# Transformer step with recurrent, sliding-window and memory attention, gated merge, feed-forward

A Trainium2 kernel in Tile, and a series of changes to it. Each change is traced through the code, then its result is given.

The kernel normalises the input and the memory, splits operands into high and low parts, and forms each linear product from three matmuls (`mm3`). A recurrent phase and then an attention phase run as Python generators whose PE instructions are interleaved with the weight products of the `big` PSUM pool. In the attention phase `manual_schedule(engines=MANUAL)` keeps PE in program order, while the framework places the other engines and inserts every semaphore. Scores and transposes go through `sm` tiles, prompt outputs through `acc` and sample outputs through `accs`; together with `big` these fill the eight PSUM banks. The branches are merged with gates, then projected, and passed through a convolutional feed-forward layer.

## The inputs

The reference program's inputs, by name, type and shape:

~~~text
x_prompt: float32 [1, 256, 2048]
x_sample: float32 [8, 8, 2048]
cache_swa_k: float32 [8, 128, 4, 64]
cache_swa_v: float32 [8, 128, 4, 64]
cache_mem_k: float32 [8, 256, 4, 128]
cache_mem_v: float32 [8, 256, 4, 128]
state_rwkv_shift: float32 [8, 2560]
state_rwkv_wkv: float32 [8, 12, 64, 64]
state_ffn_conv: float32 [8, 2, 5632]
mem_prompt: float32 [1, 256, 2048]
g_pre_mix: float32 [2048]
w_in: float32 [2048, 10496]
mu_rwkv: float32 [2560]
w_decay_up: float32 [64, 768]
w0_decay: float32 [768]
w_a_up: float32 [64, 768]
a0: float32 [768]
w_gate_up: float32 [128, 768]
k_k: float32 [768]
k_a: float32 [768]
r_k: float32 [12, 64]
ln_x_w: float32 [768]
ln_x_b: float32 [768]
swa_sinks: float32 [12]
g_mem: float32 [2048]
w_mem_kv: float32 [2048, 1024]
w_br_rwkv: float32 [768, 2048]
w_br_swa: float32 [768, 2048]
w_br_mem: float32 [512, 2048]
w_o: float32 [2048, 2048]
g_post_mix: float32 [2048]
g_pre_ffn: float32 [2048]
w_ffn_up: float32 [2048, 11264]
conv_w: float32 [3, 5632]
conv_b: float32 [5632]
w_ffn_down: float32 [5632, 2048]
g_post_ffn: float32 [2048]
~~~

## The kernel

This version passes the check below. Parts that the changes do not touch are left out, as marked.

~~~python
from collections import deque
from contextlib import ExitStack
import math
import concourse.bass as bass
import concourse.tile as tile
from concourse import mybir
from concourse._compat import with_exitstack
F32 = mybir.dt.float32
F32R = mybir.dt.float32r
AF = mybir.ActivationFunctionType
ALU = mybir.AluOpType
AX = mybir.AxisListType
PSUM = bass.MemoryType.PSUM
T = 320
TP = 256
TS = 64
C2 = 0.5 * math.exp(-0.5)
NEG = -1.0e30
WPRI = 2000
FILL = (3, 2, 3, 2, 2, 2)
MANUAL = {mybir.EngineType.PE}
MAN2 = {mybir.EngineType.PE, mybir.EngineType.Activation, mybir.EngineType.DVE, mybir.EngineType.Pool}
LA_DMA, LA_SPLIT = 4, 2
HOP = 1.2
HV = (0, 1) * 8
TAIL = ((0, 1, 0), (11, 1, 1), (1, 2, 0), (3, 2, 0), (12, 1, 1), (5, 2, 0), (13, 1, 1), (7, 2, 0), (14, 1, 1), (9, 2, 0), (15, 1, 1))
E0 = 9.0
KKN, TRN_V, PRE = 3.2, 3.6, 4.8
NRM = (4, 3, 2)
UPQ = 7
RST = 2.5
SLV = 2.4
NI_LAT = 6.0
BLK_LAT = 6.0
IT_LAT = 8.0
SOFT = 3.5
SSOFT2, TRN2 = 9.0, 3.6
TRN = 2.0
O_MQ, O_LORA, O_RW, O_G0, O_K, O_V, O_Q, O_G1, O_G2 = 0, 4, 6, 24, 40, 42, 44, 50, 66
CONST_COLS = dict(ident=128, bones=128, ones=1, rmask=320, tmask=64, tmask_s=64, smask=4)
PARAM_COLS = dict(g_pre=16, g_mem=16, g_post_mix=16, g_pre_ffn=16, g_post_ffn=16, mu=20, w0=6, a0=6,
                  kk=6, ka=6, rk=6, lnw=6, lnb=6, cw0=44, cw1=44, cw2=44, cb=44)
def _offsets(cols):
    out, o = {}, 0
    for n, c in cols.items():
        out[n] = slice(o, o + c)
        o += c
    return out, o
COFF, NCONST = _offsets(CONST_COLS)
POFF, NPARAM = _offsets(PARAM_COLS)
@with_exitstack
def tile_hybrid_step(ctx: ExitStack, tc: tile.TileContext, i, o):
    nc = tc.nc
    V, A, G, PE = nc.vector, nc.scalar, nc.gpsimd, nc.tensor
    const = ctx.enter_context(tc.tile_pool(name="const", bufs=1, side="left"))
    wraw = ctx.enter_context(tc.tile_pool(name="wraw", bufs=3, side="left"))
    whl = ctx.enter_context(tc.tile_pool(name="whl", bufs=3, side="left"))
    bigs = ctx.enter_context(ExitStack())
    big = bigs.enter_context(tc.tile_pool(name="big", bufs=2, space=PSUM))
    cst = const.tile([128, NCONST], F32, name="cst")
    prm = const.tile([128, NPARAM], F32, name="prm")
    C = {n: cst[:, s] for n, s in COFF.items()}
    P = {n: prm[:, s] for n, s in POFF.items()}
    def col(name, j=0):
        s = POFF[name]
        return prm[:, s.start + j:s.start + j + 1]
    wpri = [1]
    def wchunk(src, n, raw=None, pin=False, hl=None):
        with tc.high_priority(offset=wpri[0]):
            if raw is None:
                raw = wraw.tile([128, 1024], F32, tag="raw", name="raw")[:, :n]
# ... lines 72 to 74 left out
            if hl is None:
                h = whl.tile([128, 1024], F32R, tag="wh", name="wh")[:, :n]
                l = whl.tile([128, 1024], F32R, tag="wl", name="wl")[:, :n]
# ... lines 78 to 82 left out
    def mm3(ps, h, l, xh, xl, start, stop):
        PE.matmul(ps, h, xh, start=start, stop=False)
        PE.matmul(ps, h, xl, start=False, stop=False)
        PE.matmul(ps, l, xh, start=False, stop=stop)
    def linear(src, nk, xs, n=T):
        nonlocal big
        ps = big.tile([128, 512], F32, tag="big", name="bigps")[:, :n]
        k = 0
        while k < nk:
            m = min(8, nk - k)
            h, l = wchunk(src[:, k * 128:(k + m) * 128], m * 128)
            for j in range(m):
                xh, xl = xs(k + j)
                mm3(ps, h[:, j * 128:(j + 1) * 128], l[:, j * 128:(j + 1) * 128], xh, xl, k + j == 0, k + j == nk - 1)
            k += m
        return ps
    mhalf = const.tile([128, 8], F32, name="mhalf")
    G.memset(mhalf, -0.5)
    TB = ((0, 0, 128), (128, 0, 128), (192, 64, 128))
    def rstd(psum, pool, sq, nh, scale=None, add=None, tbs=TB, pin=False, ex=None):
        n = nh * len(tbs)
        pst = psum.tile([128, 512], F32, tag="sm", name="sm")
# ... lines 105 to 111 left out
        v = pool.tile([128, 8], F32, tag="rsv", name="rsv")[:, :n]
        V.tensor_scalar(out=v, in0=pst[:, 0:n], scalar1=scale, scalar2=add, op0=ALU.mult, op1=ALU.add)
        r = pool.tile([128, 8], F32, tag="rsr", name="rsr")[:, :n]
# ... lines 115 to 119 left out
    def spread(psum, ex, nh, tbs=TB):
        ps = psum.tile([128, 512], F32, tag="sm", name="sm")
        n = 0
        for j, (_, c0, c1) in enumerate(tbs):
            lhs = ex[:, j:j + 1].to_broadcast([128, 128]) if nh == 1 else ex[:, j, :]
            PE.matmul(ps[:, n:n + c1 - c0], lhs, C["ident"][:, c0:c1], start=True, stop=True)
            n += c1 - c0
        return ps[:, :n]
    def split(h, l, src):
        A.copy(out=h, in_=src)
        V.tensor_sub(out=l, in0=src, in1=h.bitcast(F32))
    nc.sync.dma_start(out=prm, in_=i["param"])
    xst = ctx.enter_context(ExitStack())
    xp = xst.enter_context(tc.tile_pool(name="xp", bufs=1, side="left"))
    XH = xp.tile([128, 16, T], F32R, name="XH")
    XL = xp.tile([128, 16, T], F32R, name="XL")
    ph1 = ctx.enter_context(ExitStack())
    ap = ph1.enter_context(tc.tile_pool(name="ap", bufs=1, side="left"))
    mkT = ap.tile([128, 4, 256], F32, tag="mkT", name="mkT")
    mv = ap.tile([128, 2, 512], F32, tag="mv", name="mv")
    QKV = ap.tile([128, 10, T], F32, tag="QKV", name="QKV")
    MQ = ap.tile([128, 4, T], F32, tag="MQ", name="MQ")
    xs = lambda k: (XH[:, k, :], XL[:, k, :])
    with tc.tile_pool(name="st", bufs=1, side="right") as st, tc.tile_pool(name="st2", bufs=3, side="right") as st2, \
            tc.tile_pool(name="psk", bufs=4, space=PSUM) as pskp, tc.tile_pool(name="smp0", bufs=2, space=PSUM) as smp, \
            tc.manual_schedule(engines=MAN2):
        MH = st.tile([128, 16, 256], F32R, name="MH")
        ML = st.tile([128, 16, 256], F32R, name="ML")
        xf = st.tile([128, 16, T], F32, name="xf")
        macc = st.tile([128, 2, 256], F32, name="macc")
        xacc = st.tile([128, 2, T], F32, name="xacc")
        psk = [pskp.tile([128, 512], F32, tag="psk", name="psk")[:, :256] for _ in range(4)]
        psv = [big.tile([128, 512], F32, tag="big", name="bigps") for _ in range(2)]
        QF = QKV.rearrange("p m t -> p (m t)")
        spare = [QF[:, q * 1024:q * 1024 + 1024] for q in range(3)]
        def load(dst, src):
            tc.keep_in_program_order(nc.sync.dma_start(out=dst, in_=src))
            return dst
        def raw(q):
            return spare[q // 2] if q < 6 and q % 2 else wraw.tile([128, 1024], F32, tag="raw", name="raw")
        def halves(r, n):
            h = whl.tile([128, 1024], F32R, tag="wh", name="wh")[:, :n]
            l = whl.tile([128, 1024], F32R, tag="wl", name="wl")[:, :n]
            A.copy(out=h, in_=r)
            return h, l
        KR = [(0, 1), (1, 1)] + [(k, 2) for k in range(2, 16, 2)]
        nq = [0]
        def kload(k0, kn):
            m2 = load(st2.tile([128, 2, 256], F32, tag="m2", name="m2", bufs=4)[:, :kn], i["memT"][:, k0:k0 + kn, :])
            r = raw(nq[0])[:, :512 * kn]
            nq[0] += 1
            load(r.rearrange("p (m c) -> p m c", m=4), i["wmk"][:, :, 128 * k0:128 * (k0 + kn)].rearrange("m p c -> p m c"))
            return m2, r
        def kprep(k0, kn, m2, r):
            h, l = halves(r, 512 * kn)
            for j in range(kn):
                k = k0 + j
                if k % 2 and k > 1:
                    A.activation(out=MH[:, k, :], in_=m2[:, j], func=AF.Copy, scale=col("g_mem", k))
                else:
                    V.tensor_scalar(out=MH[:, k, :], in0=m2[:, j], scalar1=col("g_mem", k), scalar2=None, op0=ALU.mult)
            sq = st2.tile([128, 2, 256], F32, tag="msq", name="msq", bufs=2)[:, :kn]
            A.activation(out=sq, in_=m2, func=AF.Square)
            for j in range(kn):
                V.scalar_tensor_tensor(out=ML[:, k0 + j, :], in0=m2[:, j], scalar=col("g_mem", k0 + j),
                                       in1=MH[:, k0 + j, :].bitcast(F32), op0=ALU.mult, op1=ALU.subtract)
            V.tensor_sub(out=l, in0=r, in1=h.bitcast(F32))
            for j in range(kn):
                ac = macc[:, (k0 + j) % 2]
                if k0 + j < 2:
                    G.tensor_copy(out=ac, in_=sq[:, j])
                else:
                    G.tensor_add(out=ac, in0=ac, in1=sq[:, j])
            for j in range(kn):
                k = k0 + j
                for m in range(4):
                    js = slice((m * kn + j) * 128, (m * kn + j + 1) * 128)
                    mm3(psk[m], h[:, js], l[:, js], MH[:, k, :], ML[:, k, :], k == 0, k == 15)
        def xload(g):
            load(xf[:, 4 * g:4 * g + 4, :], i["xT"][:, 4 * g:4 * g + 4, :])
        def xsquare(g):
            sq = st2.tile([128, 4, T], F32, tag="xsq", name="xsq", bufs=2)
            A.activation(out=sq, in_=xf[:, 4 * g:4 * g + 4, :], func=AF.Square)
            if g == 0:
                G.tensor_add(out=xacc, in0=sq[:, 0:2], in1=sq[:, 2:4])
            else:
                V.tensor_add(out=xacc, in0=xacc, in1=sq[:, 0:2])
                V.tensor_add(out=xacc, in0=xacc, in1=sq[:, 2:4])
        def vmm(c, half=(0, 1)):
            h, l = vw[c]
            for j in half:
                k = 2 * c + j
                hh, ll = h[:, j * 512:(j + 1) * 512], l[:, j * 512:(j + 1) * 512]
                for tb in range(2):
                    xh, xl = MH[:, k, tb * 128:(tb + 1) * 128], ML[:, k, tb * 128:(tb + 1) * 128]
                    PE.matmul(psv[tb], xh, hh, start=k == 0, stop=False)
                    PE.matmul(psv[tb], xh, ll, start=False, stop=False)
                    PE.matmul(psv[tb], xl, hh, start=False, stop=k == 15)
        def normed(k):
            t = st2.tile([128, T], F32, tag="xn", name="xn")
            V.scalar_tensor_tensor(out=t, in0=xf[:, k, :], scalar=col("g_pre", k), in1=SX, op0=ALU.mult, op1=ALU.mult)
            A.copy(out=XH[:, k, :], in_=t)
            G.tensor_sub(out=XL[:, k, :], in0=t, in1=XH[:, k, :].bitcast(F32))
        ld = [kload(*KR[q]) for q in range(3)]
        for q in range(9):
            if q + 3 < 9:
                ld.append(kload(*KR[q + 3]))
                if q == 3:
                    load(cst, i["const"])
            kprep(*KR[q], *ld[q])
        vr, vw = [], []
        def vload(c):
            vr.append(load(spare[c // 2] if c % 2 and c < 6 else wraw.tile([128, 1024], F32, tag="raw", name="raw"), i["wmv"][c]))
        def vprep(c):
            h, l = halves(vr[c], 1024)
            V.tensor_sub(out=l, in0=vr[c], in1=h.bitcast(F32))
            vw.append((h, l))
        for g in range(4):
            vload(g)
# ... lines 239 to 243 left out
        vmm(0)
        smt = rstd(smp, st2, [macc[:, 0], macc[:, 1]], 1, scale=1.0 / 2048, add=1e-6, tbs=TB[:2])
        vload(4)
        vprep(2)
        xsquare(2)
        vmm(1)
        SM = st.tile([128, 256], F32, name="SM")
        SX = st.tile([128, T], F32, name="SX")
        sm = spread(smp, smt, 1, tbs=TB[:2])
        xsquare(3)
        A.copy(out=SM, in_=sm)
        vload(5)
        vprep(3)
        vmm(2)
        xr = rstd(smp, st, [xacc[:, 0, :], xacc[:, 1, :]], 1, scale=1.0 / 2048, add=1e-6)
        vload(6)
        vprep(4)
        vmm(3, (0,))
        sx = spread(smp, xr, 1)
        vload(7)
        vprep(5)
        A.copy(out=SX, in_=sx)
# ... lines 266 to 285 left out
    orpool = orp.enter_context(tc.tile_pool(name="orp", bufs=1, side="right"))
    ORH = orpool.tile([128, 6, T], F32R, name="ORH")
    ORL = orpool.tile([128, 6, T], F32R, name="ORL")
    def chunks(ap):
        return ap.rearrange("p (c t) -> p c t", t=32)
    jobs, threads = deque(), []
    clock = [0.0]
    def push(src, nk, xsel, done, ready=None):
        ch = [[src[:, k * 128:min(k + 8, nk) * 128], min(8, nk - k), None, None] for k in range(0, nk, 8)]
        jobs.append(dict(nk=nk, xs=xsel, done=done, ready=ready, ch=ch, k=0, ps=None))
    def prefetch():
# ... lines 297 to 302 left out
        with tc.high_priority(offset=wpri[0]):
            for c in upcoming[:LA_DMA + 1]:
                if c[2] is None:
                    c[2] = wraw.tile([128, 1024], F32, tag="raw", name="raw")[:, :c[1] * 128]
                    nc.sync.dma_start(out=c[2], in_=c[0])
            for c in upcoming[:LA_SPLIT + 1]:
                if c[3] is None:
                    h = whl.tile([128, 1024], F32R, tag="wh", name="wh")[:, :c[1] * 128]
                    l = whl.tile([128, 1024], F32R, tag="wl", name="wl")[:, :c[1] * 128]
# ... lines 312 to 314 left out
    def step():
# ... lines 316 to 321 left out
        if j["ps"] is None:
            j["ps"] = big.tile([128, 512], F32, tag="big", name="bigps")[:, :T]
# ... lines 324 to 332 left out
    def spawn(gen):
        threads.append([gen, clock[0], None])
# ... lines 335 to 356 left out
    with tc.tile_pool(name="rws", bufs=1, side="right") as rws, tc.tile_pool(name="rwp", bufs=2, side="right") as rwp, \
            tc.tile_pool(name="rwm", bufs=2, side="right") as rwm, tc.tile_pool(name="rw1", bufs=1, side="right") as rw1, \
            tc.tile_pool(name="dsc", bufs=2, space=bass.MemoryType.DRAM) as dsc, \
            tc.tile_pool(name="pea", bufs=2, space=PSUM) as pea, tc.tile_pool(name="pch", bufs=2, space=PSUM) as pch, \
            tc.tile_pool(name="pso", bufs=1, space=PSUM) as psop, tc.tile_pool(name="psb", bufs=1, space=PSUM) as psbp, \
            tc.manual_schedule(engines=MANUAL):
        rwt = est.enter_context(tc.tile_pool(name="rwt", bufs=6, side="left"))
        lw = rws.tile([128, 2, 768], F32, name="lw")
        nc.gpsimd.dma_start(out=lw, in_=i["lora"])
        shs = rws.tile([128, 20, 8], F32, name="shs")
        nc.gpsimd.dma_start(out=shs, in_=i["shift"])
        shout = rws.tile([128, 20, 9], F32, name="shout")
        hw = rws.tile([128, 38], F32, name="hw")
# ... lines 370 to 373 left out
        hka = rws.tile([128, 6], F32, name="hka")
        V.tensor_scalar(out=hka, in0=P["ka"], scalar1=0.5, scalar2=None, op0=ALU.mult)
        rcst = rws.tile([128, 448], F32, name="rcst")
        nc.gpsimd.dma_start(out=rcst, in_=i["rinit"])
        E = rcst[:, 0:192].rearrange("p (i t) -> p i t", t=32)
        DI = rcst[:, 192:448].rearrange("p (b i t) -> p b i t", i=8, t=8)
        lora = [rws.tile([128, T], F32, name=f"lora{j}") for j in range(2)]
        its = [rws.tile([128, 5, 64], F32, name=f"IT{j}") for j in range(2)]
        for j in range(2):
            G.memset(its[j], 0.0)
        AB = rws.tile([128, 7, 128], F32, name="AB")
        G.memset(AB, 0.0)
        PTz = rws.tile([128, 2, 64], F32, name="PTz")
        G.memset(PTz, 0.0)
        def tt():
            return rwt.tile([128, T], F32, tag="t", name="rt")
        def tp():
            return rwp.tile([128, T], F32, tag="p", name="rp")
        def shifted(ps, tix, out):
            pad = rwt.tile([128, 332], F32, tag="pad", name="pad", bufs=1)
# ... lines 394 to 404 left out
        def lora_done(j):
            def done(ps):
                shifted(ps, 18 + j, lora[j])
                state[f"lora{j}"] = True
                if j == 0:
                    A.activation(out=lora[0][0:64, :], in_=lora[0][0:64, :], func=AF.Tanh)
                else:
                    A.activation(out=lora[1], in_=lora[1], func=AF.Tanh, scale=0.5)
                    V.tensor_scalar(out=lora[1], in0=lora[1], scalar1=0.5, scalar2=0.5, op0=ALU.mult, op1=ALU.add)
            return done
        rkv = {}
        def rw_done(hp, n, tix):
            def done(ps):
                rkv[hp, n] = rwt.tile([128, T], F32, tag="rkv", name="rkv", bufs=6)
                shifted(ps, tix, rkv[hp, n])
            return done
        def fill_done(dst, j):
            def done(ps):
                A.copy(out=dst[:, j, :], in_=ps)
            return done
        def gate0_done(m):
            def done(ps):
                A.activation(out=state["merged"][m], in_=ps, func=AF.Tanh, scale=0.5)
            return done
        def early(hp):
# ... lines 430 to 432 left out
            psz, psa = (pea.tile([128, 512], F32, tag="sm", name="sm")[:, :T] for _ in range(2))
# ... lines 434 to 439 left out
            L = tt()
# ... lines 441 to 455 left out
            pc = rwm.tile([128, 16], F32, tag="pc", name="pc")
            G.tensor_copy(out=pc[:, 0:8], in_=eL[:, 31:TP:32])
            G.tensor_copy(out=pc[:, 8:16], in_=eL[:, TP + 7:T:8])
            psn = pea.tile([128, 512], F32, tag="sm", name="sm")[:, :T]
# ... lines 460 to 469 left out
            ar = rwm.tile([128, 2, T], F32, tag="ar", name="ar")
            bk = rwt.tile([128, 10, 64], F32, tag="bk", name="bk", bufs=1)
# ... lines 472 to 477 left out
            BT = rwm.tile([128, 10, 128], F32, tag="BT", name="BT")
            AU = rwm.tile([128, 10, 128], F32, tag="AU", name="AU")
            AP = rwm.tile([128, 5, 128], F32, tag="AP", name="AP")
            fss = [slice(64 * h, 64 * h + 64) for h in range(2)]
            def scores(pv, lo, hi):
                for c in range(lo, hi):
                    for fs in fss:
                        PE.matmul(pv[fs, c - lo, :].rearrange("p (x t) -> p x t", x=2), bk[fs, c, :], ar[fs, :, 32 * c:32 * c + 32], start=True, stop=True)
            def masked(pv, lo, hi, mask):
                V.tensor_mul(out=BT[:, lo:hi, 64:128], in0=pv, in1=C[mask].unsqueeze(1).to_broadcast([128, hi - lo, 64]))
            ps1 = pea.tile([128, 512], F32, tag="sm", name="sm").rearrange("p (c t) -> p c t", t=64)
            ps2 = pea.tile([128, 512], F32, tag="sm", name="sm").rearrange("p (c t) -> p c t", t=64)
# ... lines 490 to 493 left out
            sc = dsc.tile([20, 32, 32], F32, tag="sc", name="sc")
            for h in range(2):
                nc.gpsimd.dma_start(out=sc[10 * h:10 * h + 10].rearrange("u j t -> j u t"), in_=BT[64 * h:64 * h + 32, :, 96:128])
            NI = rw1.tile([128, 32, 32], F32, tag="NI", name="NI")
# ... lines 498 to 502 left out
            ps1 = pea.tile([128, 512], F32, tag="sm", name="sm")
            ps2 = pea.tile([128, 512], F32, tag="sm", name="sm")
# ... lines 505 to 507 left out
            def turned(ps, src):
                for g in range(3):
                    w = 128 if g < 2 else 64
                    PE.transpose(ps[0:w, 128 * g:128 * g + 128], src[:, 128 * g:128 * g + w], C["ident"])
# ... lines 512 to 525 left out
            ps1 = pea.tile([128, 512], F32, tag="sm", name="sm")
# ... lines 527 to 533 left out
            ps1 = pea.tile([128, 512], F32, tag="sm", name="sm").rearrange("p (c t) -> p c t", t=64)
# ... lines 535 to 539 left out
            psb = pea.tile([128, 512], F32, tag="sm", name="sm")[:, :T]
            PE.matmul(psb, C["bones"], sr, start=True, stop=True)
            yield lambda: state["or"] >= hp - 1
            bonus = rwm.tile([128, T], F32, tag="bonus", name="bonus")
# ... lines 544 to 546 left out
        def inverse(hp, NI, it):
            yield lambda: state["inv"] == hp
            yield NI_LAT
            R = rw1.tile([128, 6, 32], F32, tag="R", name="R")
            W = rw1.tile([128, 6, 8], F32, tag="W", name="W")
            prod = rw1.tile([128, 576], F32, tag="prod", name="prod")
            NF = NI[0:120].rearrange("p j t -> p (j t)")
# ... lines 554 to 576 left out
            sc2 = dsc.tile([20, 36, 32], F32, tag="sc2", name="sc2")
            nc.gpsimd.dma_start(out=sc2.rearrange("u i t -> (u i) t").rearrange("(p i) t -> p i t", i=6), in_=R[0:120])
            yield lambda: state["late"] >= hp - 1
            IT = its[hp % 2]
# ... lines 581 to 587 left out
        def late(hp, ar, pc, bonus, BT, it, AU, AP):
            yield lambda: state["late"] == hp
            cs = slice(hp * 128, hp * 128 + 128)
            S0 = rw1.tile([128, 8, 64], F32, tag="S0", name="S0")
            nc.gpsimd.dma_start(out=S0, in_=i["wkv"][hp])
            yield lambda: it[0] is not None
            IT = it[0]
            fss = [slice(64 * h, 64 * h + 64) for h in range(2)]
            uss = [slice(64 * h, 64 * h + 32) for h in range(2)]
            def bank():
                return pch.tile([128, 512], F32, tag="sm", name="sm")
            def solve(ps, lo, hi):
                for p in range(lo, hi):
                    for fs in fss:
                        PE.matmul(ps[fs, 128 * (p - lo):128 * (p - lo) + 128], IT[fs, p, :], AP[fs, p, :], start=True, stop=True)
            def solved(ps, lo, hi):
                for q in range(2):
                    for h in range(2):
                        (A.copy if h else V.tensor_copy)(out=AU[uss[h], 2 * lo + q:2 * hi:2, :],
                                                         in_=ps[64 * h + 32 * q:64 * h + 32 * q + 32, 0:128 * (hi - lo)].rearrange("p (c f) -> p c f", f=128))
# ... lines 608 to 621 left out
            UVm = rw1.tile([128, 512], F32, tag="UVm", name="UVm").rearrange("p (c s v) -> p c s v", s=4, v=64)
# ... lines 623 to 640 left out
            psb = psbp.tile([128, 512], F32, tag="psb", name="psb")
            pso = psop.tile([128, 512], F32, tag="acc", name="pso")
# ... lines 643 to 646 left out
            SA = rw1.tile([128, 8, 64], F32, tag="SA", name="SA")
# ... lines 648 to 680 left out
            psm = pea.tile([128, 512], F32, tag="sm", name="sm")[:, :T]
# ... lines 682 to 686 left out
            ex = rstd(pea, rw1, sq, 2, scale=1.0 / 64, add=6.4e-4,
                      ex=rw1.tile([128, 512], F32, tag="UVm", name="rex")[:, 0:384].rearrange("p (b f) -> p b f", f=128))
# ... lines 689 to 693 left out
            psg = pea.tile([128, 512], F32, tag="sm", name="sm")[:, :T]
# ... lines 695 to 699 left out
        def allearly():
            for hp in range(6):
                yield from early(hp)
# ... lines 703 to 716 left out
        gp = ph1.enter_context(tc.tile_pool(name="gp", bufs=1, side="left", reuse_waits="tile"))
        state["merged"] = merged = [gp.tile([128, T], F32, name=f"merged{m}") for m in range(16)]
        br_ready = lambda: state["or"] == 6
        rwdone = [0]
        def br_done(m):
            def done(ps):
                V.scalar_tensor_tensor(out=merged[m], in0=merged[m], scalar=1.0, in1=ps, op0=ALU.add, op1=ALU.mult)
                rwdone[0] += 1
            return done
# ... lines 726 to 730 left out
    def halved(m):
        if m == 0:
            mq = ap.tile([128, 4 * T], F32R, tag="MQ", name="mgq")
            mk = ap.tile([128, 1024], F32R, tag="mkT", name="mgk")
            mgt.extend([(mq[:, 0:320], mq[:, 320:640]), (mq[:, 640:960], mq[:, 960:1280]), (mk[:, 0:320], mk[:, 320:640])])
        h, l = mgt[m]
        A.activation(out=h, in_=merged[m], func=AF.Copy, scale=0.5)
        V.scalar_tensor_tensor(out=l, in0=merged[m], scalar=0.5, in1=h.bitcast(F32), op0=ALU.mult, op1=ALU.subtract)
    with tc.tile_pool(name="at", bufs=1, side="right") as at, tc.tile_pool(name="at2", bufs=2, side="right") as at2, \
            tc.tile_pool(name="smp1", bufs=4, space=PSUM) as smp, tc.tile_pool(name="accp", bufs=1, space=PSUM) as accp, \
            tc.manual_schedule(engines=MANUAL):
        OSH = at.tile([128, 6, T], F32R, name="OSH")
        OSL = at.tile([128, 6, T], F32R, name="OSL")
        OMH = at.tile([128, 4, T], F32R, name="OMH")
        OML = at.tile([128, 4, T], F32R, name="OML")
        amask = at.tile([128, 768], F32, name="amask")
        nc.gpsimd.dma_start(out=amask, in_=i["amask"])
        snk = at.tile([128, 16], F32, name="snk")
        nc.gpsimd.dma_start(out=snk, in_=i["sinks"])
        def gate_done(m, hold):
            def done(ps):
                hold[m] = at2.tile([128, T], F32, tag="gt", name="gt")
                A.activation(out=hold[m], in_=ps, func=AF.Tanh, scale=0.5)
            return done
        def gbr_done(m, hold, last):
            def done(ps):
                V.scalar_tensor_tensor(out=hold[m], in0=hold[m], scalar=1.0, in1=ps, op0=ALU.add, op1=ALU.mult)
                V.tensor_add(out=merged[m], in0=merged[m], in1=hold[m])
                if last and m < 3:
                    halved(m)
                state["left"] -= 1
            return done
# ... lines 763 to 770 left out
        MS = 128.0 ** -0.5
        def softmax(src, n, scale, th, keep=None):
            mx = at2.tile([128, 1], F32, tag="mx" + th, name="mx")
            V.tensor_reduce(out=mx, in_=src, axis=AX.X, op=ALU.max)
            V.tensor_scalar(out=mx, in0=mx, scalar1=-scale, scalar2=None, op0=ALU.mult)
            pr = at2.tile([128, 384], F32, tag="pr" + th, name="pr")[:, :n]
            sm = at2.tile([128, 1], F32, tag="sum" + th, name="sum")
# ... lines 778 to 784 left out
        def transposed(pr, widths, th):
            pst = smp.tile([128, 512], F32, tag="sm", name="sm")
            for j, (lo, w) in enumerate(widths):
                PE.transpose(pst[0:w, 128 * j:128 * j + 128], pr[:, lo:lo + w], C["ident"])
            pt = at2.tile([128, 384], F32, tag="pt" + th, name="pt")
            if all(w == 128 for _, w in widths):
                V.tensor_copy(out=pt[:, :128 * len(widths)], in_=pst[:, :128 * len(widths)])
            else:
                for j, (lo, w) in enumerate(widths):
                    V.tensor_copy(out=pt[0:w, 128 * j:128 * j + 128], in_=pst[0:w, 128 * j:128 * j + 128])
            return pt
        def mem_unit(h, qb, pso):
            pss = smp.tile([128, 512], F32, tag="sm", name="sm")
            PE.matmul(pss[:, 0:256], MQ[:, h, 128 * qb:128 * qb + 128], mkT[:, h, :], start=True, stop=True)
            pr = softmax(pss[:, 0:256], 256, MS, "p")
            yield SOFT
            pt = transposed(pr, ((0, 128), (128, 128)), "p")
            yield TRN
            if qb == 0:
                pso.append(accp.tile([128, 512], F32, tag="acc", name="pso"))
            for kb in range(2):
                PE.matmul(pso[0][:, 128 * qb:128 * qb + 128], mv[:, kb, 128 * h:128 * h + 128],
                          pt[:, 128 * kb:128 * kb + 128], start=kb == 0, stop=kb == 1)
        def mem_prompt(h):
            pso = []
            for qb in range(2):
                yield from mem_unit(h, qb, pso)
            split(OMH[:, h, 0:TP], OML[:, h, 0:TP], pso[0][:, 0:TP])
            state["om"] += 1
        def mem_sample():
            for b in range(8):
                bg, s = b // 4, b % 4
                if s == 0:
                    po = accp.tile([128, 512], F32, tag="accs", name="psos")
                ck = at2.tile([128, 4, 256], F32, tag="ck", name="ck")
                nc.gpsimd.dma_start(out=ck, in_=i["cmk"][b])
                cv = at2.tile([128, 2, 512], F32, tag="cv", name="cv")
                nc.gpsimd.dma_start(out=cv, in_=i["cmv"][b])
                yield 4.0
                pss = smp.tile([128, 512], F32, tag="sm", name="sm")
                qc = TP + 32 * bg
                for h in range(4):
                    PE.matmul(pss[32 * h:32 * h + 32, 0:256], MQ[:, h, qc:qc + 32], ck[:, h, :], start=True, stop=True,
                              tile_position=(0, 32 * h))
                pr = softmax(pss[:, 0:256], 256, MS, "s", C["smask"][:, s:s + 1])
                yield SOFT
                pt = transposed(pr, ((0, 128), (128, 128)), "s")
                yield TRN
                for kb in range(2):
                    for h in range(4):
                        PE.matmul(po[32 * h:32 * h + 32, 0:128], pt[:, 128 * kb + 32 * h:128 * kb + 32 * h + 32],
                                  cv[:, kb, 128 * h:128 * h + 128], start=s + kb == 0, stop=s + kb == 4, tile_position=(0, 32 * h))
                if s == 3:
                    ob = at2.tile([128, 128], F32, tag="ob", name="ob")
                    A.copy(out=ob, in_=po[:, 0:128])
                    yield TRN
                    pst = smp.tile([128, 512], F32, tag="sm", name="sm")
                    PE.transpose(pst[:, 0:128], ob, C["ident"])
                    split(OMH[:, :, qc:qc + 32], OML[:, :, qc:qc + 32], pst[:, 0:128].rearrange("p (h t) -> p h t", t=32))
            state["om"] += 1
        Vt = at.tile([128, 2, 256], F32, name="Vt")
        Vn = at.tile([64, 256], F32, name="Vn")
        QS = at.tile([128, 2, 8, 32], F32, name="QS")
        def values():
            for j in range(2):
                pst = smp.tile([128, 512], F32, tag="sm", name="sm")
# ... lines 851 to 865 left out
        def sink_softmax(src, mask, n, sinkcol, blocks, th):
            pr = sm_ = at2.tile([128, 384], F32, tag="pr" + th, name="pr")[:, :n]
            V.tensor_add(out=sm_, in0=src, in1=mask)
            nb = len(blocks)
            st_ = at2.tile([128, 8], F32, tag="stat" + th, name="stat")
            for j, (lo, hi) in enumerate(blocks):
                V.tensor_reduce(out=st_[:, j:j + 1], in_=sm_[:, lo:hi], axis=AX.X, op=ALU.max)
            V.tensor_scalar(out=st_[:, 0:nb], in0=st_[:, 0:nb], scalar1=0.125, scalar2=sinkcol, op0=ALU.mult, op1=ALU.max)
            V.tensor_scalar(out=st_[:, 2:2 + nb], in0=st_[:, 0:nb], scalar1=-1.0, scalar2=None, op0=ALU.mult)
            A.activation(out=st_[:, 4:4 + nb], in_=st_[:, 0:nb], func=AF.Exp, scale=-1.0, bias=sinkcol)
            for j, (lo, hi) in enumerate(blocks):
                A.activation(out=pr[:, lo:hi], in_=sm_[:, lo:hi], func=AF.Exp, scale=0.125, bias=st_[:, 2 + j:3 + j],
                             accum_out=st_[:, 6 + j:7 + j])
            V.tensor_add(out=st_[:, 4:4 + nb], in0=st_[:, 4:4 + nb], in1=st_[:, 6:6 + nb])
            V.reciprocal(out=st_[:, 4:4 + nb], in_=st_[:, 4:4 + nb])
            for j, (lo, hi) in enumerate(blocks):
                V.tensor_scalar(out=pr[:, lo:hi], in0=pr[:, lo:hi], scalar1=st_[:, 4 + j:5 + j], scalar2=None, op0=ALU.mult)
            return pr
        halves2 = [slice(64 * r, 64 * r + 64) for r in range(2)]
        def swa_prompt(ti):
            kt = 6 + ti // 3
            pss = [smp.tile([128, 512], F32, tag="sm", name="sm") for _ in range(2)]
            for lo, hi, q0, k1 in ((0, 128, 0, 128), (128, 384, 128, 256)):
                for c in range(2):
                    for r, rs in enumerate(halves2):
                        qs = slice(64 * (c ^ r), 64 * (c ^ r) + 64)
                        PE.matmul(pss[r][qs, lo:hi], QKV[rs, ti, q0 + qs.start:q0 + qs.stop], QKV[rs, kt, 0:k1], start=True, stop=True)
            prs = []
            for r in range(2):
                head = 6 * (ti // 3) + 3 * r + ti % 3
                prs.append(sink_softmax(pss[r][:, 0:384], amask[:, 0:384], 384, snk[:, head:head + 1], ((0, 128), (128, 384)), "p"))
            yield SSOFT2
            pts = [transposed(pr, ((0, 128), (128, 128), (256, 128)), "p") for pr in prs]
            yield TRN2
            pso = accp.tile([128, 512], F32, tag="acc", name="pso")
            vd = [slice(64 * (2 * (ti // 3) + r), 64 * (2 * (ti // 3) + r) + 64) for r in range(2)]
            for r, rs in enumerate(halves2):
                PE.matmul(pso[rs, 0:256], Vt[:, 0, vd[r]], pts[r][:, 0:256], start=True, stop=False)
            for r, rs in enumerate(halves2):
                PE.matmul(pso[rs, 128:256], Vt[:, 1, vd[r]], pts[r][:, 256:384], start=False, stop=True)
            split(OSH[:, ti, 0:TP], OSL[:, ti, 0:TP], pso[:, 0:TP])
            state["os"] += 1
        def swa_sample(n2):
            for bg in range(2):
                po = accp.tile([128, 512], F32, tag="accs", name="psos")
                ck = at2.tile([128, 4, 128], F32, tag="ck", name="sck")
                nc.gpsimd.dma_start(out=ck, in_=i["csk"][4 * bg:4 * bg + 4, :, n2, :].rearrange("b p j -> p b j"))
                cv = at2.tile([128, 4, 128], F32, tag="cv", name="scv")
                nc.gpsimd.dma_start(out=cv, in_=i["csv"][4 * bg:4 * bg + 4, :, 128 * n2:128 * n2 + 128].rearrange("b p d -> p b d"))
                yield 4.0
                pss = [smp.tile([128, 512], F32, tag="sm", name="sm") for _ in range(2)]
                for s in range(4):
                    for r, rs in enumerate(halves2):
                        q = QS[rs, n2, 4 * bg + s, :]
                        PE.matmul(pss[r][32 * s:32 * s + 32, 0:128], q, ck[rs, s, :], start=True, stop=True,
                                  tile_position=(64 * r, 32 * s))
                        PE.matmul(pss[r][32 * s:32 * s + 32, 128:192], q, QKV[rs, 6 + n2, TP:T], start=True, stop=True,
                                  tile_position=(64 * r, 32 * s))
                prs = [sink_softmax(pss[r][:, 0:192], amask[:, 384 + 192 * bg:576 + 192 * bg], 192,
                                    snk[:, 12 + 2 * n2 + r:13 + 2 * n2 + r], ((0, 192),), "s") for r in range(2)]
                yield SSOFT2
                pts = [transposed(pr, ((0, 128), (128, 64)), "s") for pr in prs]
                yield TRN2
                for r, rs in enumerate(halves2):
                    PE.matmul(po[:, rs], pts[r][0:64, 128:256], Vn[:, 128 * n2 + 64 * r:128 * n2 + 64 * r + 64], start=r == 0, stop=False,
                              skip_group_check=True)
                for r, rs in enumerate(halves2):
                    for s in range(4):
                        PE.matmul(po[32 * s:32 * s + 32, rs], pts[r][:, 32 * s:32 * s + 32], cv[:, s, rs], start=False, stop=True,
                                  tile_position=(0, 32 * s), skip_group_check=True)
                ob = at2.tile([128, 128], F32, tag="ob", name="ob")
                A.copy(out=ob, in_=po[:, 0:128])
                yield TRN
                pst = smp.tile([128, 512], F32, tag="sm", name="sm")
                PE.transpose(pst[:, 0:128], ob, C["ident"])
                src = pst[:, 0:128].rearrange("p (s g t) -> p g s t", g=4, t=8)[:, 0:3]
                h, l = (z[:, 3 * n2:3 * n2 + 3, TP + 32 * bg:TP + 32 * bg + 32].rearrange("p g (s t) -> p g s t", t=8) for z in (OSH, OSL))
                split(h, l, src)
            state["os"] += 1
        def seq(*gens):
            for g in gens:
                yield from g
# ... lines 948 to 952 left out
    big = bigc.enter_context(tc.tile_pool(name="bigb", bufs=6, space=PSUM, side="right"))
    orp.close()
    hp_ = ctx.enter_context(tc.tile_pool(name="hp", bufs=1, side="right"))
    hres = hp_.tile([128, 16, T], F32, name="hres")
    S2 = hp_.tile([128, T], F32, name="S2")
    wx = ctx.enter_context(ExitStack())
    W4 = wx.enter_context(tc.tile_pool(name="w4", bufs=1, side="left")).tile([128, 2, 1024], F32R, name="W4")
    with tc.tile_pool(name="mg", bufs=1, side="right") as mg, tc.tile_pool(name="mg2", bufs=2, side="right") as mg2, \
            tc.tile_pool(name="smp2", bufs=2, space=PSUM) as smp:
        MG = [mg.tile([128, 1024 + 13 * T], F32R, name=f"MG{q}") for q in range(2)]
# ... lines 963 to 965 left out
        oacc = mg.tile([128, T], F32, name="oacc")
        for m in range(16):
            nc.gpsimd.dma_start(out=merged[m], in_=i["xT"][:, m, :])
        qf = ap.tile([128, 10 * T], F32R, tag="QKV", name="wq")
        vf = ap.tile([128, 1024], F32R, tag="mv", name="wv")
# ... lines 971 to 973 left out
        def upchunk(q):
            wc[q] = wchunk(i["wup"][q % 4][:, q // 4 * 1024:q // 4 * 1024 + 1024], 1024, hl=spare.get(q))
        def warm(n):
            ps = big.tile([128, 512], F32, tag="big", name="bigps")[:, :T]
            for _ in range(n):
                PE.matmul(ps, wc[1][0][:, 0:128], mgt[15][0], start=True, stop=True)
        def stats(pst, sqs, q0, nq):
            for q, sq_ in enumerate(sqs, q0):
                for j, (t0, _, _) in enumerate(TB):
                    PE.matmul(pst[:, j:j + 1], sq_[:, t0:t0 + 128], C["ones"][:, 0:1], start=q + j == 0, stop=q == nq - 1,
                              skip_group_check=True)
        def scale_of(pst):
            v = mg2.tile([128, 8], F32, tag="rsv", name="rsv")[:, :3]
            V.tensor_scalar(out=v, in0=pst[:, 0:3], scalar1=1.0 / 2048, scalar2=1e-6, op0=ALU.mult, op1=ALU.add)
            r = mg2.tile([128, 8], F32, tag="rsr", name="rsr")[:, :3]
            G.tensor_tensor(out=r, in0=v, in1=mhalf[:, :3], op=ALU.pow)
            return r
        order = ExitStack()
        for m in range(16):
            ps = linear(i["wo"][m], 16, lambda k: mgt[k])
            if m == 15:
                pss = [big.tile([128, 512], F32, tag="big", name="bigps")[:, :T] for _ in range(4)]
# ... lines 996 to 999 left out
                pst = smp.tile([128, 512], F32, tag="sm", name="sm")
                stats(pst, [oacc], 0, 2)
                warm(3)
            sq = mg2.tile([128, T], F32, tag="sq", name="sq", bufs=3)
# ... lines 1004 to 1014 left out
        SO = spread(smp, rs, 1)
        warm(9)
        def low(k):
            V.scalar_tensor_tensor(out=XL[:, k, :], in0=hres[:, k, :], scalar=col("g_pre_ffn", k),
                                   in1=XH[:, k, :].bitcast(F32), op0=ALU.mult, op1=ALU.subtract)
# ... lines 1020 to 1041 left out
        pst = smp.tile([128, 512], F32, tag="sm", name="sm")
# ... lines 1043 to 1048 left out
    with tc.tile_pool(name="ff", bufs=1, side="left") as ff, tc.tile_pool(name="fft", bufs=2, side="left") as fft, \
            tc.tile_pool(name="ffa", bufs=16, side="left") as ffa, tc.tile_pool(name="smp3", bufs=2, space=PSUM) as smp:
        yacc = ff.tile([128, 16, T], F32, name="yacc")
        cst_in = ff.tile([128, 44, 8, 2], F32, name="cst_in")
        nc.gpsimd.dma_start(out=cst_in, in_=i["conv"])
        cout = ff.tile([128, 44, 9, 2], F32, name="cout")
        facc = ff.tile([128, T], F32, name="facc")
        j = 0
        for g, gn in enumerate((8, 8, 8, 8, 8, 4)):
            fs = []
            for jj in range(gn):
                psz = first.pop(0) if first else linear(i["wup"][2 * j], 16, xs)
                zp = fft.tile([128, 340], F32, tag="zp", name="zp")
# ... lines 1062 to 1069 left out
                c = fft.tile([128, 336], F32, tag="cv", name="cv")
# ... lines 1071 to 1075 left out
                vs = fft.tile([128, T], F32, tag="vs", name="vs")
# ... lines 1077 to 1080 left out
                fh = ffa.tile([128, T], F32R, tag="fh", name="fh")
                fl = ffa.tile([128, T], F32R, tag="fl", name="fl")
# ... lines 1083 to 1088 left out
            for m in range(16):
# ... lines 1090 to 1095 left out
                if g == 5:
                    sq = fft.tile([128, T], F32, tag="sq", name="sq")
# ... lines 1098 to 1104 left out
        SY = ff.tile([128, T], F32, name="SY")
        pst = smp.tile([128, 512], F32, tag="sm", name="sm")
        wps = smp.tile([128, 512], F32, tag="sm", name="sm")[:, :T]
# ... lines 1108 to 1114 left out
        v = fft.tile([128, 8], F32, tag="rsv", name="rsv")[:, :3]
        V.tensor_scalar(out=v, in0=pst[:, 0:3], scalar1=1.0 / 2048, scalar2=1e-6, op0=ALU.mult, op1=ALU.add)
        r = fft.tile([128, 8], F32, tag="rsr", name="rsr")[:, :3]
        G.tensor_tensor(out=r, in0=v, in1=mhalf[:, :3], op=ALU.pow)
        bigc.close()
        with tc.tile_pool(name="pt", bufs=3, space=PSUM) as ptp:
            sy = spread(smp, r, 1)
            A.copy(out=SY, in_=sy)
            for m, n, en in TAIL:
# ... lines 1124 to 1129 left out
                t = ptp.tile([128, 2, 512], F32, tag="t", name="pt")[:, :n, :T]
# ... lines 1131 to 1168 left out
def kernel(x_prompt, x_sample, cache_swa_k, cache_swa_v, cache_mem_k, cache_mem_v,
# ... lines 1170 to 1177 left out
    A = np.ascontiguousarray
    def mtiles(w):
        K, M = w.shape
        return A(np.asarray(w).reshape(K // 128, 128, M // 128, 128).transpose(2, 1, 0, 3).reshape(M // 128, 128, -1))
    def fcol(v):
        return np.asarray(v).reshape(-1, 128).T
# ... lines 1184 to 1218 left out
    sinks = A(np.concatenate([np.broadcast_to(sk, (128, 12)), np.tile(srow, (4, 1))], 1))
# ... lines 1220 to 1236 left out
    ins = {n: nc.dram_tensor("in_" + n, a.shape, F32, kind="ExternalInput").ap() for n, a in arrays.items()}
    oaps = {n: nc.dram_tensor("out_" + n, s, F32, kind="ExternalOutput").ap() for n, s in outs.items()}
# ... lines 1239 to 1256 left out
~~~

## The check

Each version is built for the chip and then run in the instruction-level simulator with its race detector on. The run must end, and the outputs must be finite and agree with the reference within bounds. A version can fail by a data race (a PSUM bank conflict among them), a semaphore race, a deadlock, NaN or inf, wrong values, a read of memory that it has not written, or a refusal by the build. The simulator fills memory that was never written with NaN and refuses most reads of bytes that still belong to an earlier tile. Tile gives a tile its slot at its first write; tiles of one tag take their slots in the order in which the code first writes them, while other ready work may be reordered; a deadlock over slots is found when the kernel is built.

## Change 1, to the kernel above

~~~diff
--- before.py
+++ after.py
@@ -737,7 +737,7 @@
         A.activation(out=h, in_=merged[m], func=AF.Copy, scale=0.5)
         V.scalar_tensor_tensor(out=l, in0=merged[m], scalar=0.5, in1=h.bitcast(F32), op0=ALU.mult, op1=ALU.subtract)
     with tc.tile_pool(name="at", bufs=1, side="right") as at, tc.tile_pool(name="at2", bufs=2, side="right") as at2, \
-            tc.tile_pool(name="smp1", bufs=4, space=PSUM) as smp, tc.tile_pool(name="accp", bufs=1, space=PSUM) as accp, \
+            tc.tile_pool(name="smp1", bufs=3, space=PSUM) as smp, tc.tile_pool(name="accp", bufs=2, space=PSUM) as accp, \
             tc.manual_schedule(engines=MANUAL):
         OSH = at.tile([128, 6, T], F32R, name="OSH")
         OSL = at.tile([128, 6, T], F32R, name="OSL")
@@ -800,22 +800,20 @@
             yield SOFT
             pt = transposed(pr, ((0, 128), (128, 128)), "p")
             yield TRN
-            if qb == 0:
-                pso.append(accp.tile([128, 512], F32, tag="acc", name="pso"))
             for kb in range(2):
-                PE.matmul(pso[0][:, 128 * qb:128 * qb + 128], mv[:, kb, 128 * h:128 * h + 128],
+                PE.matmul(pso[:, 128 * qb:128 * qb + 128], mv[:, kb, 128 * h:128 * h + 128],
                           pt[:, 128 * kb:128 * kb + 128], start=kb == 0, stop=kb == 1)
         def mem_prompt(h):
-            pso = []
+            pso = accp.tile([128, 512], F32, tag="acc", name="pso")
             for qb in range(2):
                 yield from mem_unit(h, qb, pso)
-            split(OMH[:, h, 0:TP], OML[:, h, 0:TP], pso[0][:, 0:TP])
+            split(OMH[:, h, 0:TP], OML[:, h, 0:TP], pso[:, 0:TP])
             state["om"] += 1
         def mem_sample():
             for b in range(8):
                 bg, s = b // 4, b % 4
                 if s == 0:
-                    po = accp.tile([128, 512], F32, tag="accs", name="psos")
+                    po = accp.tile([128, 512], F32, tag="accs", name="psos", bufs=1)
                 ck = at2.tile([128, 4, 256], F32, tag="ck", name="ck")
                 nc.gpsimd.dma_start(out=ck, in_=i["cmk"][b])
                 cv = at2.tile([128, 2, 512], F32, tag="cv", name="cv")
@@ -883,6 +881,7 @@
             return pr
         halves2 = [slice(64 * r, 64 * r + 64) for r in range(2)]
         def swa_prompt(ti):
+            pso = accp.tile([128, 512], F32, tag="acc", name="pso")
             kt = 6 + ti // 3
             pss = [smp.tile([128, 512], F32, tag="sm", name="sm") for _ in range(2)]
             for lo, hi, q0, k1 in ((0, 128, 0, 128), (128, 384, 128, 256)):
@@ -897,7 +896,6 @@
             yield SSOFT2
             pts = [transposed(pr, ((0, 128), (128, 128), (256, 128)), "p") for pr in prs]
             yield TRN2
-            pso = accp.tile([128, 512], F32, tag="acc", name="pso")
             vd = [slice(64 * (2 * (ti // 3) + r), 64 * (2 * (ti // 3) + r) + 64) for r in range(2)]
             for r, rs in enumerate(halves2):
                 PE.matmul(pso[rs, 0:256], Vt[:, 0, vd[r]], pts[r][:, 0:256], start=True, stop=False)
@@ -907,32 +905,31 @@
             state["os"] += 1
         def swa_sample(n2):
             for bg in range(2):
-                po = accp.tile([128, 512], F32, tag="accs", name="psos")
+                po = accp.tile([128, 512], F32, tag="accs", name="psos", bufs=1)
                 ck = at2.tile([128, 4, 128], F32, tag="ck", name="sck")
                 nc.gpsimd.dma_start(out=ck, in_=i["csk"][4 * bg:4 * bg + 4, :, n2, :].rearrange("b p j -> p b j"))
                 cv = at2.tile([128, 4, 128], F32, tag="cv", name="scv")
                 nc.gpsimd.dma_start(out=cv, in_=i["csv"][4 * bg:4 * bg + 4, :, 128 * n2:128 * n2 + 128].rearrange("b p d -> p b d"))
                 yield 4.0
-                pss = [smp.tile([128, 512], F32, tag="sm", name="sm") for _ in range(2)]
+                pss = smp.tile([128, 512], F32, tag="sm", name="sm")
                 for s in range(4):
                     for r, rs in enumerate(halves2):
                         q = QS[rs, n2, 4 * bg + s, :]
-                        PE.matmul(pss[r][32 * s:32 * s + 32, 0:128], q, ck[rs, s, :], start=True, stop=True,
+                        PE.matmul(pss[32 * s:32 * s + 32, 256 * r:256 * r + 128], q, ck[rs, s, :], start=True, stop=True,
                                   tile_position=(64 * r, 32 * s))
-                        PE.matmul(pss[r][32 * s:32 * s + 32, 128:192], q, QKV[rs, 6 + n2, TP:T], start=True, stop=True,
+                        PE.matmul(pss[32 * s:32 * s + 32, 256 * r + 128:256 * r + 192], q, QKV[rs, 6 + n2, TP:T], start=True, stop=True,
                                   tile_position=(64 * r, 32 * s))
-                prs = [sink_softmax(pss[r][:, 0:192], amask[:, 384 + 192 * bg:576 + 192 * bg], 192,
+                prs = [sink_softmax(pss[:, 256 * r:256 * r + 192], amask[:, 384 + 192 * bg:576 + 192 * bg], 192,
                                     snk[:, 12 + 2 * n2 + r:13 + 2 * n2 + r], ((0, 192),), "s") for r in range(2)]
                 yield SSOFT2
                 pts = [transposed(pr, ((0, 128), (128, 64)), "s") for pr in prs]
                 yield TRN2
                 for r, rs in enumerate(halves2):
-                    PE.matmul(po[:, rs], pts[r][0:64, 128:256], Vn[:, 128 * n2 + 64 * r:128 * n2 + 64 * r + 64], start=r == 0, stop=False,
-                              skip_group_check=True)
+                    PE.matmul(po[:, rs], pts[r][0:64, 128:256], Vn[:, 128 * n2 + 64 * r:128 * n2 + 64 * r + 64], start=True, stop=False)
                 for r, rs in enumerate(halves2):
                     for s in range(4):
                         PE.matmul(po[32 * s:32 * s + 32, rs], pts[r][:, 32 * s:32 * s + 32], cv[:, s, rs], start=False, stop=True,
-                                  tile_position=(0, 32 * s), skip_group_check=True)
+                                  tile_position=(0, 32 * s))
                 ob = at2.tile([128, 128], F32, tag="ob", name="ob")
                 A.copy(out=ob, in_=po[:, 0:128])
                 yield TRN
~~~

The change gives `acc` two slots and `smp1` three, moves the `pso` allocations earlier, packs both `swa_sample` score blocks into one `pss` bank, and starts both `po` groups with `start=True`. Two things are to be checked: whether three `sm` slots serve every interleaving of the attention threads, and whether each `po` column half still adds its later matmuls to its first one's sum.

`big` has 2 banks; the diff gives `smp1` 3, `acc` 2 and `accs` 1, which makes 8. `swa_prompt` writes two `pss` and hands both to `sink_softmax` before `yield SSOFT2`, and `transposed` copies its `pst` before returning. In the printed lines two live `sm` tiles are the most, so three slots serve.

In `po`, `r` = 1 now also has `start=True`. By the Trainium skill's page "PSUM — Partial Sum Buffer" this clears the written bits of the whole bank in every quadrant written. The later `start=False` matmuls of `r` = 0 then overwrite the `Vn` product: wrong sums. The score matmuls precede these, so another fault is met first.

The packed `pss` is one bank. At `s` = 0, `r` = 0 writes partitions 0-31 from stationary rows 0-63; the next matmul, `r` = 1, writes partitions 0-31 from rows 64-127. That page calls such writes from different row tiles a collision, and PE program order puts no wait between them. Writes of 64 and 128 columns race.

Verdict: it fails with a data race.

Result: the version failed with a data race.

~~~text
PsumBankConflict: PSUM bank conflict (core 0): PE WRITE(sm_7249) and the earlier PE WRITE(sm_7249) both use PSUM bank 3, partitions 0-31, and nothing orders them: the earlier instruction is PE instruction #4238 and engine PE is only synchronized with PE instructions through #4203. PSUM collision: two Tensor Engine matmuls from different row tiles (stationary operands at SBUF partitions 0 and 64, tiling mode 64x32) write the same PSUM bank quadrant (partitions 0-31 and 0-31) without ordering. The PE array runs different row tiles of one tiling mode concurrently; on trn2 this is NRT error 1004 (PSUM_COLLISION) at 4 or more fp32 columns per matmul and silently wrong sums at 1-2 columns. Order the two with a semaphore wait, or put them on different banks. (neuron-cc's scheduler fences such pairs, in a pass concourse does not run; Tile serializes the accesses to each PSUM bank.)
[cut]
~~~

## Change 2, to the kernel above

This one passes the check and is taken as given; a later change starts from it.

~~~diff
--- before.py
+++ after.py
@@ -800,22 +800,20 @@
             yield SOFT
             pt = transposed(pr, ((0, 128), (128, 128)), "p")
             yield TRN
-            if qb == 0:
-                pso.append(accp.tile([128, 512], F32, tag="acc", name="pso"))
             for kb in range(2):
-                PE.matmul(pso[0][:, 128 * qb:128 * qb + 128], mv[:, kb, 128 * h:128 * h + 128],
+                PE.matmul(pso[:, 128 * qb:128 * qb + 128], mv[:, kb, 128 * h:128 * h + 128],
                           pt[:, 128 * kb:128 * kb + 128], start=kb == 0, stop=kb == 1)
         def mem_prompt(h):
-            pso = []
+            pso = accp.tile([128, 512], F32, tag="acc", name="pso")
             for qb in range(2):
                 yield from mem_unit(h, qb, pso)
-            split(OMH[:, h, 0:TP], OML[:, h, 0:TP], pso[0][:, 0:TP])
+            split(OMH[:, h, 0:TP], OML[:, h, 0:TP], pso[:, 0:TP])
             state["om"] += 1
         def mem_sample():
             for b in range(8):
                 bg, s = b // 4, b % 4
                 if s == 0:
-                    po = accp.tile([128, 512], F32, tag="accs", name="psos")
+                    po = accp.tile([128, 512], F32, tag="accs", name="psos", bufs=1)
                 ck = at2.tile([128, 4, 256], F32, tag="ck", name="ck")
                 nc.gpsimd.dma_start(out=ck, in_=i["cmk"][b])
                 cv = at2.tile([128, 2, 512], F32, tag="cv", name="cv")
~~~

## Change 3, on top of change 2

This one passes the check and is taken as given; a later change starts from it.

~~~diff
--- before.py
+++ after.py
@@ -34,7 +34,7 @@
 BLK_LAT = 6.0
 IT_LAT = 8.0
 SOFT = 3.5
-SSOFT2, TRN2 = 9.0, 3.6
+SSOFT = 6.0
 TRN = 2.0
 O_MQ, O_LORA, O_RW, O_G0, O_K, O_V, O_Q, O_G1, O_G2 = 0, 4, 6, 24, 40, 42, 44, 50, 66
 CONST_COLS = dict(ident=128, bones=128, ones=1, rmask=320, tmask=64, tmask_s=64, smask=4)
@@ -879,58 +879,53 @@
             for j, (lo, hi) in enumerate(blocks):
                 V.tensor_scalar(out=pr[:, lo:hi], in0=pr[:, lo:hi], scalar1=st_[:, 4 + j:5 + j], scalar2=None, op0=ALU.mult)
             return pr
-        halves2 = [slice(64 * r, 64 * r + 64) for r in range(2)]
         def swa_prompt(ti):
-            kt = 6 + ti // 3
-            pss = [smp.tile([128, 512], F32, tag="sm", name="sm") for _ in range(2)]
-            for lo, hi, q0, k1 in ((0, 128, 0, 128), (128, 384, 128, 256)):
-                for c in range(2):
-                    for r, rs in enumerate(halves2):
-                        qs = slice(64 * (c ^ r), 64 * (c ^ r) + 64)
-                        PE.matmul(pss[r][qs, lo:hi], QKV[rs, ti, q0 + qs.start:q0 + qs.stop], QKV[rs, kt, 0:k1], start=True, stop=True)
-            prs = []
+            pso = accp.tile([128, 512], F32, tag="acc", name="pso")
             for r in range(2):
-                head = 6 * (ti // 3) + 3 * r + ti % 3
-                prs.append(sink_softmax(pss[r][:, 0:384], amask[:, 0:384], 384, snk[:, head:head + 1], ((0, 128), (128, 384)), "p"))
-            yield SSOFT2
-            pts = [transposed(pr, ((0, 128), (128, 128), (256, 128)), "p") for pr in prs]
-            yield TRN2
-            pso = accp.tile([128, 512], F32, tag="acc", name="pso")
-            vd = [slice(64 * (2 * (ti // 3) + r), 64 * (2 * (ti // 3) + r) + 64) for r in range(2)]
-            for r, rs in enumerate(halves2):
-                PE.matmul(pso[rs, 0:256], Vt[:, 0, vd[r]], pts[r][:, 0:256], start=True, stop=False)
-            for r, rs in enumerate(halves2):
-                PE.matmul(pso[rs, 128:256], Vt[:, 1, vd[r]], pts[r][:, 256:384], start=False, stop=True)
+                rs = slice(64 * r, 64 * r + 64)
+                n = 2 * (ti // 3) + r
+                head = 3 * n + ti % 3
+                kt = 6 + ti // 3
+                pss = smp.tile([128, 512], F32, tag="sm", name="sm")
+                PE.matmul(pss[:, 0:128], QKV[rs, ti, 0:128], QKV[rs, kt, 0:128], start=True, stop=True)
+                PE.matmul(pss[:, 128:384], QKV[rs, ti, 128:256], QKV[rs, kt, 0:256], start=True, stop=True)
+                pr = sink_softmax(pss[:, 0:384], amask[:, 0:384], 384, snk[:, head:head + 1], ((0, 128), (128, 384)), "p")
+                yield SSOFT
+                pt = transposed(pr, ((0, 128), (128, 128), (256, 128)), "p")
+                yield TRN
+                vd = slice(64 * n, 64 * n + 64)
+                PE.matmul(pso[rs, 0:256], Vt[:, 0, vd], pt[:, 0:256], start=True, stop=False)
+                PE.matmul(pso[rs, 128:256], Vt[:, 1, vd], pt[:, 256:384], start=False, stop=True)
             split(OSH[:, ti, 0:TP], OSL[:, ti, 0:TP], pso[:, 0:TP])
             state["os"] += 1
         def swa_sample(n2):
             for bg in range(2):
-                po = accp.tile([128, 512], F32, tag="accs", name="psos")
+                po = accp.tile([128, 512], F32, tag="accs", name="psos", bufs=1)
                 ck = at2.tile([128, 4, 128], F32, tag="ck", name="sck")
                 nc.gpsimd.dma_start(out=ck, in_=i["csk"][4 * bg:4 * bg + 4, :, n2, :].rearrange("b p j -> p b j"))
                 cv = at2.tile([128, 4, 128], F32, tag="cv", name="scv")
                 nc.gpsimd.dma_start(out=cv, in_=i["csv"][4 * bg:4 * bg + 4, :, 128 * n2:128 * n2 + 128].rearrange("b p d -> p b d"))
                 yield 4.0
-                pss = [smp.tile([128, 512], F32, tag="sm", name="sm") for _ in range(2)]
-                for s in range(4):
-                    for r, rs in enumerate(halves2):
-                        q = QS[rs, n2, 4 * bg + s, :]
-                        PE.matmul(pss[r][32 * s:32 * s + 32, 0:128], q, ck[rs, s, :], start=True, stop=True,
+                for r in range(2):
+                    rs = slice(64 * r, 64 * r + 64)
+                    n = 2 * n2 + r
+                    pss = smp.tile([128, 512], F32, tag="sm", name="sm")
+                    for s in range(4):
+                        b = 4 * bg + s
+                        q = QS[rs, n2, b, :]
+                        PE.matmul(pss[32 * s:32 * s + 32, 0:128], q, ck[rs, s, :], start=True, stop=True,
                                   tile_position=(64 * r, 32 * s))
-                        PE.matmul(pss[r][32 * s:32 * s + 32, 128:192], q, QKV[rs, 6 + n2, TP:T], start=True, stop=True,
+                        PE.matmul(pss[32 * s:32 * s + 32, 128:192], q, QKV[rs, 6 + n2, TP:T], start=True, stop=True,
                                   tile_position=(64 * r, 32 * s))
-                prs = [sink_softmax(pss[r][:, 0:192], amask[:, 384 + 192 * bg:576 + 192 * bg], 192,
-                                    snk[:, 12 + 2 * n2 + r:13 + 2 * n2 + r], ((0, 192),), "s") for r in range(2)]
-                yield SSOFT2
-                pts = [transposed(pr, ((0, 128), (128, 64)), "s") for pr in prs]
-                yield TRN2
-                for r, rs in enumerate(halves2):
-                    PE.matmul(po[:, rs], pts[r][0:64, 128:256], Vn[:, 128 * n2 + 64 * r:128 * n2 + 64 * r + 64], start=r == 0, stop=False,
-                              skip_group_check=True)
-                for r, rs in enumerate(halves2):
+                    pr = sink_softmax(pss[:, 0:192], amask[:, 384 + 192 * bg:576 + 192 * bg], 192, snk[:, 12 + n:13 + n], ((0, 192),), "s")
+                    yield SSOFT
+                    pt = transposed(pr, ((0, 128), (128, 64)), "s")
+                    yield TRN
+                    vd = slice(64 * r, 64 * r + 64)
+                    PE.matmul(po[:, vd], pt[0:64, 128:256], Vn[:, 64 * n:64 * n + 64], start=True, stop=False)
                     for s in range(4):
-                        PE.matmul(po[32 * s:32 * s + 32, rs], pts[r][:, 32 * s:32 * s + 32], cv[:, s, rs], start=False, stop=True,
-                                  tile_position=(0, 32 * s), skip_group_check=True)
+                        PE.matmul(po[32 * s:32 * s + 32, vd], pt[:, 32 * s:32 * s + 32], cv[:, s, vd], start=False, stop=True,
+                                  tile_position=(0, 32 * s))
                 ob = at2.tile([128, 128], F32, tag="ob", name="ob")
                 A.copy(out=ob, in_=po[:, 0:128])
                 yield TRN
~~~

## Change 4, on top of change 3

~~~diff
--- before.py
+++ after.py
@@ -737,7 +737,7 @@
         A.activation(out=h, in_=merged[m], func=AF.Copy, scale=0.5)
         V.scalar_tensor_tensor(out=l, in0=merged[m], scalar=0.5, in1=h.bitcast(F32), op0=ALU.mult, op1=ALU.subtract)
     with tc.tile_pool(name="at", bufs=1, side="right") as at, tc.tile_pool(name="at2", bufs=2, side="right") as at2, \
-            tc.tile_pool(name="smp1", bufs=4, space=PSUM) as smp, tc.tile_pool(name="accp", bufs=1, space=PSUM) as accp, \
+            tc.tile_pool(name="smp1", bufs=3, space=PSUM) as smp, tc.tile_pool(name="accp", bufs=2, space=PSUM) as accp, \
             tc.manual_schedule(engines=MANUAL):
         OSH = at.tile([128, 6, T], F32R, name="OSH")
         OSL = at.tile([128, 6, T], F32R, name="OSL")
@@ -800,14 +800,16 @@
             yield SOFT
             pt = transposed(pr, ((0, 128), (128, 128)), "p")
             yield TRN
+            if qb == 0:
+                pso.append(accp.tile([128, 512], F32, tag="acc", name="pso"))
             for kb in range(2):
-                PE.matmul(pso[:, 128 * qb:128 * qb + 128], mv[:, kb, 128 * h:128 * h + 128],
+                PE.matmul(pso[0][:, 128 * qb:128 * qb + 128], mv[:, kb, 128 * h:128 * h + 128],
                           pt[:, 128 * kb:128 * kb + 128], start=kb == 0, stop=kb == 1)
         def mem_prompt(h):
-            pso = accp.tile([128, 512], F32, tag="acc", name="pso")
+            pso = []
             for qb in range(2):
                 yield from mem_unit(h, qb, pso)
-            split(OMH[:, h, 0:TP], OML[:, h, 0:TP], pso[:, 0:TP])
+            split(OMH[:, h, 0:TP], OML[:, h, 0:TP], pso[0][:, 0:TP])
             state["om"] += 1
         def mem_sample():
             for b in range(8):
~~~

The change takes one buffer from `smp1`, gives `accp` a default of two, and returns the `pso` allocation to `mem_unit` through a list filled at `qb == 0`. Two things are to be checked: whether `big`, `sm`, `acc` and `accs` together fit the eight PSUM banks, and whether three `sm` slots let the interleaved prompt and sample threads proceed in PE order.

`smp1` has 3 banks for `sm`. The `accp` default of 2 applies to `acc`, while both `accs` calls, in `mem_sample` and `swa_sample`, state `bufs=1`. With the 2 banks of `big` the sum is 2 + 3 + 2 + 1 = 8, which is all of PSUM, and the two requests for `accs` agree.

Each `pss` in `mem_unit`, `mem_sample`, `swa_prompt` and `swa_sample` goes to its softmax before the next yield, and `transposed` copies `pst` out before it returns. One such tile's readers are thus emitted before the next such tile's first write, whichever generator runs between. The closing `pst` of the sample generators goes to `split` at once; of `values` only the first lines are printed. Three slots exceed the need of these generators. The readers in the softmax and in `transposed` write `mx`, `pr`, `sum` or `pt` tiles, whose two slots per tag are freed by instructions emitted earlier, so every wait points back in PE order.

For `acc`, the list is filled at `qb == 0`, directly before the first matmul into `pso[0]`, and `qb` = 1 reuses that entry. A `pso` held over yields now leaves a second slot free. Nothing waits on itself.

Verdict: it passes the check.

Result: the version passed the check.

## Change 5, to the kernel above

~~~diff
--- before.py
+++ after.py
@@ -224,8 +224,9 @@
         for q in range(9):
             if q + 3 < 9:
                 ld.append(kload(*KR[q + 3]))
-                if q == 3:
+                if q == 5:
                     load(cst, i["const"])
+                    load(prm[:, 32:], i["param"][:, 32:])
             kprep(*KR[q], *ld[q])
         vr, vw = [], []
         def vload(c):
@@ -248,7 +249,6 @@
         xsquare(2)
         vmm(1)
         SM = st.tile([128, 256], F32, name="SM")
-        SX = st.tile([128, T], F32, name="SX")
         sm = spread(smp, smt, 1, tbs=TB[:2])
         xsquare(3)
         A.copy(out=SM, in_=sm)
@@ -259,10 +259,9 @@
         vload(6)
         vprep(4)
         vmm(3, (0,))
-        sx = spread(smp, xr, 1)
+        SX = spread(smp, xr, 1)
         vload(7)
         vprep(5)
-        A.copy(out=SX, in_=sx)
         vmm(3, (1,))
         vmm(4)
         nk = 0
~~~

The change loads `cst` two rounds later, adds a second load of `prm[:, 32:]`, and leaves `SX` in the PSUM tile that `spread` returns instead of copying it to SBUF. Two things are to be checked: whether the `sm` slot behind `SX` stays valid and readable through every `normed` call, and whether the `cst` and `prm` loads are ordered correctly against all their readers.

The `sm` tag of `smp0` has two slots. Its printed tiles are, in order, that of `rstd` for `smt`, `sm`, that of `rstd` for `xr`, and `SX`. The first three are read by `V.tensor_scalar` or `A.copy(out=SM, in_=sm)` before `SX` is first written, so a slot is free. A slot is released only after all accesses of its tile, hence `SX` stays valid through every `normed`, and the other slot remains. `normed` reads `SX` with VectorE beside `xf` from SBUF; the Trainium skill's page "PSUM — Partial Sum Buffer" allows one PSUM tensor input. Its GpSimd line reads only `t` and `XH`.

The test `q == 5` lies under `q + 3 < 9`, so it holds once, and `kload` of round 8 has already been emitted. Both loads thus stand behind every load that `kprep` needs. `cst` is read by `spread` after the loop and waits for its load. `g_pre` and `g_mem` occupy columns 0-31 of `prm`; the second load rewrites columns 32 onward with the same values, ordered by its overlap with the first.

Verdict: it passes the check.

Result: the version passed the check.
